# A change to a kernel

A Trainium2 kernel in raw Bass. Each change is traced through the code before it is run; then its result is given, and at the end why.

## The inputs

From the reference program:

~~~python
D_MODEL = 1024
BATCH = 1
SEQ = 512
DEPTH = 2
GRID_W = 64
NA_HEADS = 4
NA_HEAD_DIM = 64
NA_KH = 8
NA_KW = 16
NA_QB = 16
MLA_HEADS = 4
MLA_Q_LORA = 256
MLA_KV_LORA = 128
MLA_NOPE = 64
MLA_ROPE = 32
MLA_V = 64
GQA_HEADS = 8
GQA_KV_HEADS = 2
GQA_HEAD_DIM = 64
N_BRANCHES = 3
FFN_HIDDEN = -(-8 * D_MODEL // (3 * 256)) * 256
Q_BLOCK = 128
ROPE_THETA = 10000.0
AXIAL_THETA = 10000.0
NORM_EPS = 1e-6
N_MOD = 6
DEPTH_2 = 1
CHUNK = 64
EPS = 1e-6
D_A = D_MODEL
CONV_A = 3
D_B = D_MODEL
LRU_HEADS = 16
LRU_BW = D_B // LRU_HEADS
CONV_B = 4
LRU_C = 8.0
D_C = D_MODEL
RWKV_HEAD = 64
RWKV_HEADS = D_C // RWKV_HEAD
R_W = 64
R_A = 64
R_V = 32
R_G = 128
LNX_EPS = RWKV_HEAD * 1e-5
D_FF = 4 * D_MODEL
N_BRANCH = 3
COLS_A = 3 * D_A
COLS_B = 2 * D_B
COLS_GATE = N_BRANCH * D_MODEL
COLS_C = 3 * D_C + R_W + R_A + R_G
N_IN = COLS_A + COLS_B + COLS_GATE + COLS_C
_drawn_inputs = setup_inputs
def setup_inputs(seed=0):
    out = dict(first_inputs(seed))
    for name, value in second_inputs(seed + 1).items():
        if name != "x":
            out[name + "_2"] = value
    return out
def setup_inputs(seed=0):
    import zlib
    import numpy as np
    out = dict(_drawn_inputs(seed))
    spreads = {}
    factors = {'norm_mix_g': 5.019,
     'na_rpb': 4.078,
     'mla_q_norm_g': 8.0,
     'mla_kv_norm_g': 7.279,
     'gqa_q_norm_g': 8.0,
     'gqa_k_norm_g': 8.0,
     'merge_b_2': 8.0,
     'lru_conv_b_2': 8.0,
     'lru_ba_2': 172.362,
     'lru_bi_2': 64.0,
     'rwkv_w2_2': 8.0,
     'rwkv_a0_2': 5.005,
     'rwkv_a2_2': 4.858,
     'rwkv_lnx_g_2': 4.56,
     'rwkv_lnx_b_2': 33.58}
    for name, (base, spread) in spreads.items():
        noise = np.random.default_rng([zlib.crc32(name.encode()), seed]).standard_normal(out[name].shape)
        drawn = base * np.exp(spread * noise) if base else spread * noise
        out[name] = __import__('jax').numpy.asarray(drawn.astype(out[name].dtype))
    for name, factor in factors.items():
        out[name] = (out[name] * factor).astype(out[name].dtype)
    return out
~~~

## The kernel

This version passes the check below. Parts that the changes do not touch are left out, as marked.

~~~python
from contextlib import ExitStack, contextmanager
import numpy as np
import concourse.bass as bass
from concourse import mybir
ALU = mybir.AluOpType
ACT = mybir.ActivationFunctionType
AX_X = mybir.AxisListType.X
F32 = mybir.dt.float32
F32R = mybir.dt.float32r
P = 128
S = 512
D = 1024
KD = D // P
DEPTH = 2
GRID = 64
SKEW = 127 + GRID - 1
FFN = 2816
KF = FFN // P
NMOD = 6
# ... lines 20 to 24 left out
T_B2 = DEPTH * T_LAYER
# ... lines 26 to 34 left out
def att_products():
    prods, slots = [], []
    def slot(tile, col=0, cols=1024):
        slots.append((tile, col, cols))
    def add(kind, n, steps, last=True):
        prods.append((kind, n, steps, len(slots) - 1, last))
# ... lines 41 to 46 left out
    for n, t in enumerate(IN_ORDER):
# ... lines 48 to 68 left out
    return prods, slots
PRODS, SLOTS = att_products()
PIDX = {(kind, n): p for p, (kind, n, _, _, _) in enumerate(PRODS)}
# ... lines 72 to 76 left out
def ends():
    out, at = [], []
    for s in range(STEPS_ATT):
        for n, count in enumerate(fills(s)):
# ... lines 81 to 95 left out
R_LAYER = 6
# ... lines 97 to 100 left out
G_GU, G_DOWN = G_OUT + KD, G_OUT + KD + 2 * KF
G_LAYER = G_DOWN + 3 * KD
G_B2 = DEPTH * G_LAYER
def mix_products():
    at = {kind: n for n, kind in enumerate(("xb", "k", "v", "r", "small", "ca", "gb", "g0", "xa", "ba", "g1", "g2"))}
    prods, slots = [], [(T_B2, 0, 1024), (T_B2 + 1, 0, 1024)]
    def full(kind, m):
        slots.append((T_B2 + 2 + T_M * m + at[kind], 0, 1024))
        prods.append((kind, m, KD, len(slots) - 1, True))
    def small(kinds, m, col):
        slots.append((T_B2 + 2 + T_M * m + at["small"], col, 256))
        for kind in kinds:
            prods.append((kind, m, 1, len(slots) - 1, kind == kinds[-1]))
# ... lines 114 to 126 left out
    return prods, slots
MIX, MIX_SLOTS = mix_products()
MIDX = {(kind, m): p for p, (kind, m, *_) in enumerate(MIX)}
# ... lines 130 to 134 left out
P_DOWN = P_GU + 2 * KF
P_LAYER = P_DOWN + KD
P_B2 = DEPTH * P_LAYER
# ... lines 138 to 141 left out
N_ADA = DEPTH * NMOD * KD
N_FIRST = 2 * KD
def modulation():
    due, after, starts, done = {}, [], {}, 0
# ... lines 146 to 153 left out
    left = N_ADA - N_FIRST - sum(n for _, n, _ in places)
    places += [(("gu", j), left * (j + 1) // KF - left * j // KF, G_GU + 2 * j) for j in range(KF)]
    for place, n, slot in places:
        due[place] = n
        after += [slot + 3] * n
    assert len(after) == N_ADA - N_FIRST
    for n in range(1, len(after)):
        after[n] = max(after[n], after[n - 1])
        if n > 1 and after[n - 2] == after[n]:
            after[n] += 1
# ... lines 164 to 173 stand in the diff
def ring_source(g):
    if g >= G_OUT2:
        return T_OUT2 + g - G_OUT2, 0, 1024
    if g >= G_B2:
        return MIX_SLOTS[g - G_B2]
    l, n = divmod(g, G_LAYER)
    if n >= G_OUT:
        return T_LAYER * l + T_OUT + n - G_OUT, 0, 1024
    tile, col, cols = SLOTS[n]
    return T_LAYER * l + tile, col, cols
# ... lines 184 to 194 left out
RW.insert(RW.index("X3") + 1, "MT")
RW.insert(RW.index("X4") + 1, "GB")
RW.insert(RW.index("X5") + 1, "GK")
RW.insert(RW.index("GK") + 1, "T11")
COPIES = ["off", "vtok", "x6", "t6", "btok", "ktok"]
ACC, SC, PT, OB, SUM = 0, 2, 4, 6, 7
SH_M, SC_M, G_M, SH_F, SC_F, G_F = (KD * i for i in range(NMOD))
V_MIX, V_FFN, V_CQ, V_CKV, V_GQ, V_GK, V_LAYER = 0, 8, 16, 18, 19, 20, 21
HALF_SWAP = list(range(16, 32)) + list(range(16))
class Count:
    def __init__(self, const=0, terms=()):
        self.const, self.terms = const, tuple(terms)
    def __add__(self, n):
        return Count(self.const + n, self.terms)
    def __sub__(self, n):
        return self + -n
    def at(self, var, coef):
        return Count(self.const, self.terms + ((var, coef),))
    def half(self):
        assert all(c % 2 == 0 for _, c in self.terms)
        return Count(self.const // 2, ((v, c // 2) for v, c in self.terms))
    def mod(self, n):
        assert all(c % n == 0 for _, c in self.terms)
        return self.const % n
    def value(self):
        out = self.const
        for v, c in self.terms:
            out = v * c + out
        return out
# ... lines 224 to 245 left out
def three_passes(mm, out, w_hi, w_lo, r_hi, r_lo, first, last):
    mm(out, w_hi, r_hi, start=first, stop=False)
    mm(out, w_hi, r_lo, start=False, stop=False)
    return mm(out, w_lo, r_hi, start=False, stop=last)
def build(nc, x, c, weights, ada_b, vec1, rpb, vec2_in, vecx_in, tables1, out):
    dram_bias = nc.dram_tensor("bias_rows", (DEPTH * 4 * 15, 127), F32, kind="Internal")
    dram_toeplitz = nc.dram_tensor("bias_toeplitz", (DEPTH * 4, GRID, 15, SKEW), F32, kind="Internal")
    with ExitStack() as ctx:
# ... lines 254 to 257 left out
        ps = ctx.enter_context(nc.psum_tensor("ps", [P, 8, S], F32))
        xT = sb("xT", [P, KD, S])
# ... lines 260 to 273 left out
        with region:
            mod = sb("mod", [P, DEPTH * NMOD * KD], into=region)
            adab = sb("adab", [P, DEPTH * NMOD * KD], into=region)
            vl = sb("vl", [P, DEPTH * V_LAYER], into=region)
# ... lines 278 to 280 left out
            colmask = sb("colmask", [P, GRID], into=region)
            cs = sb("cs", [P, D], into=region)
            with ExitStack() as r:
                oT = sb("oT", [P, 2, 8, S], F32R, into=r)
                with ExitStack() as r2:
# ... lines 286 to 295 left out
                    with ExitStack() as r3:
                        bias = sb("bias", [P, 4, 14, GRID], into=r3)
# ... lines 298 to 302 left out
                act_f = sb("act_f", [P, 2, KF, S], F32R, into=r)
                tg = sb("tg", [P, 2, S], into=r)
            with ExitStack() as r:
                rows = sb("rows", [DEPTH * 60, 127], into=r)
                ctanh = sb("ctanh", [P, D], into=r)
# ... lines 308 to 348 left out
        s_rows = sem("s_rows")
        s_pad = sem("s_pad")
        s_bias = sem("s_bias")
# ... lines 352 to 363 left out
        h_ready, full_ready, h_rounded = sem("h_ready"), sem("full_ready"), sem("h_rounded")
# ... lines 365 to 373 left out
        vec_done, act_done = sem("vec_done"), sem("act_done")
# ... lines 375 to 377 left out
        def evacuated(eng, p):
            eng.wait_ge(bank_free[p.mod(2)], ((p - p.mod(2)).half() + C_BANK + 1).value())
        def mixed(eng, kind, m):
# ... lines 381 to 384 left out
            else:
                eng.wait_ge(part_ready, PARTS * DEPTH + sum(not x[4] for x in MIX[:p + 1]))
        def mix_bank(kind, m):
            return (P_MIX + MIDX[kind, m]) % 2
        def mix_freed(eng, kind, m):
            evacuated(eng, Count(P_MIX + MIDX[kind, m]))
        block = ctx.enter_context(nc.Block())
        @block.sync
        def _(sp):
            sp.dma_start(cs[:], c.broadcast_to([P, D])).then_inc(s_c, 16)
            for r, (what, n) in enumerate(RAW):
                if r == RING:
                    for dst, src in ((xT, x), (adab, ada_b), (vl, vec1), (tab, tables1["axial"]), (vecx, vecx_in),
                                     (tabm, tables1["rope"]), (colmask, tables1["colmask"]), (ident, tables1["ident"]),
                                     (blk, tables1["blk"])):
                        sp.dma_start(dst[:], src).then_inc(s_in, 16)
                if r >= RING:
                    before, number = RAW[r - RING]
# ... lines 403 to 410 left out
            sp.dma_start(out, xT[:]).then_inc(s_out, 16)
# ... lines 412 to 431 left out
        def _(act):
            A = nc.scalar.activation
            done = Steps(act, act_done, {}, passed)
            act.wait_ge(s_pad, 1)
            act.dma_start(rows[:, 48:79], rpb).then_inc(s_rows, 16)
            act.wait_ge(s_rows, 16)
            act.dma_start(dram_bias.ap(), rows[:]).then_inc(s_rows, 16)
            act.wait_ge(s_c, 16)
            A(ctanh[:], cs[:], ACT.Tanh, scale=0.5).then_inc(cs_tanh, 1)
            act.wait_ge(s_rows, 32)
            def toeplitz(l):
                for lh in range(4 * l, 4 * l + 4):
                    act.dma_start(bass.AP(dram_toeplitz, GRID * 15 * SKEW * lh, [[SKEW, 15], [15 * SKEW + 1, GRID], [1, 127]]),
                                  bass.AP(dram_bias, 127 * 15 * lh, [[127, 15], [0, GRID], [1, 127]])).then_inc(s_rows, 16)
            toeplitz(0)
            act.wait_ge(s_in, 16 * 9)
            def square(src, q):
                act.wait_ge(sq_used, (q + (1 - 2 + C_UNIT)).value())
                A(sq[:, q.mod(2), :], src, ACT.Square).then_inc(sq_ready, 1)
            def root(q, r, width, eps=0):
                act.wait_ge(sq_used, (q + (1 + C_UNIT)).value())
                act.wait_ge(root_used, (r + 1).value())
                A(rt, ps[:, SUM, :], ACT.Sqrt, bias=epsb[:, eps:eps + 1], scale=1.0 / width).then_inc(root_ready, 1)
            logs = []
            def inverse_root(q, r, width, eps=0):
                act.wait_ge(sq_used, (q + (1 + C_UNIT)).value())
                A(rt, ps[:, SUM, :], ACT.Ln, bias=epsb[:, eps:eps + 1], scale=1.0 / width).then_inc(log_ready, 1)
                logs.append(r)
                act.wait_ge(log_ready, len(logs))
                act.wait_ge(root_used, (r + 1).value())
                A(rs, rt, ACT.Exp, scale=-0.5).then_inc(root_ready, 1)
            def round_h(H, shift):
                for k in range(KD):
                    full = (tmp, hf)[k % 2]
                    act.wait_ge(full_ready, H + k + 1)
                    A(hR[:, 0, k, :], full, ACT.Identity, bias=lm[:, shift + k:shift + k + 1]).then_inc(h_rounded, 1)
            def norm(q, r, p):
                for k in range(KD):
# ... lines 470 to 488 stand in the diff
                        act.wait_ge(tile_used, TI + slot + 1)
                    else:
                        act.wait_ge(part_ready, PARTS * l + sum(not x[4] for x in PRODS[:p + 1]))
                def turn(j):
                    _, tile, _ = TURNS[j]
                    act.wait_ge(vt_turned, 5 * l + j + 1)
                    if 32 * l + 8 * (j // 3) > 0:
                        act.wait_ge(pv_done, 32 * l + 8 * (j // 3))
                    A(vt[:, tile].rearrange("p a n -> p (a n)"), ps[:, PT + j % 2, :], ACT.Copy).then_inc(vt_copied, 1)
                def evacuate(p):
                    kind, n = PRODS[p][:2]
                    bank = ACC + (PR + p) % 2
                    src, freed = ps[:, bank, :], bank_free[(PR + p) % 2]
# ... lines 502 to 504 left out
                    if kind == "in":
                        if n in NORMS:
                            square(src, Count(Q + KD + NORMS[n]))
                        gain = {10: V_GQ, 11: V_GQ, 12: V_GQ, 13: V_GQ, 6: V_CQ, 7: V_CQ + 1}.get(n)
                        scale = 0.125 if n in (0, 1) else 1.0 if gain is None else lvec[:, gain:gain + 1]
                        A(pj[:, n, :], src, ACT.Copy, scale=scale).then_inc(freed, 1)
# ... lines 511 to 514 left out
                    elif kind == "v":
                        A(pj[:, (8, 16)[n], :], src, ACT.Copy).then_inc(freed, 1)
                    else:
                        j = GATES.index((kind, n))
                        if j >= 2:
                            other, m = GATES[j - 2]
                            evacuated(act, Count(PR + PIDX[BRANCH_OF[other], m]))
                        A(sg[:, j % 2, :], src, ACT.Tanh, scale=0.5).then_inc(freed, 1)
                def roots(t):
                    q, r = Q + KD + NORMS[t], R + ROOT_OF[t]
                    if t in (14, 8):
                        root(Count(q), Count(r), 64 if t == 14 else 128)
                        return
                    act.wait_ge(sq_used, q + 1 + C_UNIT)
                    act.wait_ge(root_used, r + 1)
                    if t == 7:
                        A(rt[:, 0:8], ps[:, SUM, 0:8], ACT.Sqrt, bias=epsb[:, 0:1], scale=1.0 / 64)
                        A(rt[:, 8:12], ps[:, SUM, 8:12], ACT.Sqrt, bias=epsb[:, 0:1], scale=1.0 / 256).then_inc(root_ready, 1)
                    else:
# ... lines 534 to 539 stand in the diff
                    U = 64 * l + 2 * s
                    if s > 0:
                        for h in range(2):
                            u = U - 2 + h
                            act.wait_ge(p_turned, u + 1)
                            act.wait_ge(pv_done, 32 * l + s - 1) if l + s > 1 else None
                            A(pT[:, h].rearrange("p a n -> p (a n)"), ps[:, PT + h, :], ACT.Copy).then_inc(p_copied, 1)
                    if s == STEPS_ATT:
                        break
                    for h in range(2):
# ... lines 550 to 554 left out
                        A(ps[:, SC + h, :], ps[:, SC + h, :], ACT.Exp, bias=nmax[:, h:h + 1], scale=scale,
# ... lines 556 to 561 left out
                        for p, _ in ENDS[s - 1]:
                            if PRODS[p][0] == "in" and PRODS[p][1] in ROOT_LAST:
                                roots(PRODS[p][1])
                for p in range(MERGED, P_OUT):
                    evacuate(p)
                norm(Count(Q + 16), Count(R + 5), Count(PR + P_OUT))
                round_h(2 * KD * l + KD, SH_F)
                with done.loop("gu", KF // 2) as i:
                    for j in range(2):
# ... lines 571 to 576 stand in the diff
                evacuated(act, Count(P_B2 - KD + k))
                square(xT[:, k, :], q)
                act.wait_ge(sq_used, (q + C_UNIT).value())
                A(sq[:, 1, :], xT[:, k, :], ACT.Square, scale=vecx[:, X_F1 + k:X_F1 + k + 1]).then_inc(sq_ready, 1)
            act.wait_ge(sq_used, Q0 + KD + C_UNIT)
            act.wait_ge(root_used, R0)
            A(rt, ps[:, SUM, :], ACT.Ln, bias=epsb[:, 0:1], scale=1.0 / D).then_inc(log_ready, 1)
            logs.append(R0 - 1)
            act.wait_ge(log_ready, len(logs))
# ... lines 586 to 588 left out
            A(hf, hf, ACT.Ln, bias=epsb[:, 0:1], scale=1.0 / D).then_inc(log_ready, 1)
# ... lines 590 to 592 left out
            round_h(H0, 0)
            for dst, src in ((vec2[:], vec2_in), (lev[:], tables1["levels"][:, LEVELS + 2:LEVELS + 4, :]),
                             (cm[0:64], tables1["levels"][0:64, :, 0:64]), (cm[64:P], tables1["levels"][64:P, :, 64:P])):
                act.dma_start(dst, src).then_inc(s_in2, 16)
# ... lines 597 to 630 left out
            def copy(m, what, dst, src):
                act.wait_ge(mat_out, len(COPIES) * m + COPIES.index(what) + 1)
                A(dst, src, ACT.Copy).then_inc(mat_in, 1)
# ... lines 634 to 643 left out
            for m in range(KD):
# ... lines 645 to 647 left out
                take("w", m, e1[:, :, 0:P], ACT.Tanh, bias=vec(half2, W_W0), scale=0.5)
                take("a", m, aB[:], ACT.Tanh, bias=vec(half2, W_A0), scale=0.5)
# ... lines 650 to 664 left out
                take("g0", m, sg2[:, 0, :], ACT.Tanh, bias=vec(half2, W_MB), scale=0.5)
                take("wa", m, sg2[:, 1, :], ACT.Tanh, bias=vec(half2, W_BA), scale=0.5)
                take("wi", m, sg2[:, 2, :], ACT.Tanh, bias=vec(half2, W_BI), scale=0.5)
# ... lines 668 to 687 left out
                square(yB[:], Count(Q0 + 9 + 2 * m))
                act.wait_ge(igate_used, m + 1)
                take("g1", m, sg2[:, 2, :], ACT.Tanh, bias=vec(half2, W_MB + 1), scale=0.5)
                act.wait_ge(agate_used, m + 1)
                take("g2", m, sg2[:, 0, :], ACT.Tanh, bias=vec(half2, W_MB + 2), scale=0.5)
                inverse_root(Count(Q0 + 9 + 2 * m), Count(R0 + 2 + 2 * m), 64, 2)
# ... lines 694 to 698 left out
            norm(Count(Q1), Count(R1), Count(P_OUT2))
            round_h(H0 + KD, 0)
# ... lines 701 to 706 left out
            norm(Count(Q1 + KD), Count(R1 + 1), Count(P_MLP + 24 * 2 - KD))
        @block.tensor
        def _(pe):
            MM = nc.tensor.matmul
            def claim(p):
                b = p.mod(2)
                pe.wait_ge(bank_free[b], ((p - b).half() + C_BANK).value())
                return ACC + b
            def weight(slot, part, col, width=P, rows=P):
                return wR[0:rows, slot, part, col:col + width]
            def need_tile(t):
                pe.wait_ge(tile_ready, (t + 1).value())
                return t.mod(RING)
            def product(t, p, r_hi, r_lo):
                slot, bank = need_tile(t), claim(p)
                for k in range(KD):
                    mm = three_passes(MM, ps[:, bank, :], weight(slot, 0, k * P), weight(slot, 1, k * P),
                                      r_hi(k), r_lo(k), k == 0, k == KD - 1)
                mm.then_inc(tile_used, 1)
            def h_hi(k):
# ... lines 727 to 740 stand in the diff
                pe.wait_ge(acc_ready, n)
                MM(ps[:, SUM, :], ones[:], tmp, start=True, stop=False)
            def last_sums(q):
                pe.wait_ge(sq_ready, (q + KD).value())
                MM(ps[:, SUM, :], ones[:], sq[:, (q + (KD - 1)).mod(2), :], start=False, stop=True).then_inc(sq_used, 1)
            def sum_squares(q, r, n, ones_):
                pe.wait_ge(root_used, (r + 1).value())
                for k in range(n):
                    pe.wait_ge(sq_ready, (q + (k + 1)).value())
                    MM(ps[:, SUM, :], ones_[:], sq[:, (q + k).mod(2), :], start=(k == 0), stop=(k == n - 1)
                       ).then_inc(sq_used, 1)
            def steps_of(t, p, ks, r_hi, r_lo, signal, col=0, width=P):
                slot, bank = need_tile(Count(t)), claim(Count(p))
                for n, k in enumerate(ks):
                    c = col + n * width if signal is tile_used or len(ks) > 1 else col
                    mm = three_passes(MM, ps[0:width, bank, :], weight(slot, 0, c, width), weight(slot, 1, c, width),
# ... lines 757 to 764 left out
            for l in range(DEPTH):
                Q, R, PR, TI = 24 * l, R_LAYER * l, P_LAYER * l, G_LAYER * l
                H = 2 * KD * l
                if l == 0:
                    sum_squares(Count(Q), Count(R), KD, ones)
                else:
                    last_sums(Count(Q))
                def dense(first, end):
                    for p in range(first, end):
                        kind, n, _, slot, last = PRODS[p]
                        t, signal = TI + slot, tile_used if last else part_ready
                        if kind == "in":
                            yield from steps_of(t, PR + p, range(KD), h_hi, h_lo, signal)
                        elif kind in ("ga", "gb", "gc"):
                            yield from steps_of(t, PR + p, range(KD), h_hi, h_lo, signal)
                        elif kind == "q":
                            pe.wait_ge(lat_ready, 3 * l + 3)
                            slot_, bank = need_tile(Count(t)), claim(Count(PR + p))
                            for k in range(2):
                                col = k * 192 + (n % 2) * 96
                                mm = three_passes(MM, ps[0:96, bank, :], weight(slot_, 0, col, 96), weight(slot_, 1, col, 96),
# ... lines 786 to 789 left out
                        elif kind == "k":
                            slot_, bank = need_tile(Count(t)), claim(Count(PR + p))
                            col = 64 * (n % 2)
                            three_passes(MM, ps[0:64, bank, :], weight(slot_, 0, col, 64), weight(slot_, 1, col, 64),
                                         oT[:, 0, 7, :], oT[:, 1, 7, :], True, True).then_inc(signal, 1)
                            yield
                        elif kind == "v":
                            slot_, bank = need_tile(Count(t)), claim(Count(PR + p))
                            three_passes(MM, ps[:, bank, :], weight(slot_, 0, n * P), weight(slot_, 1, n * P),
                                         oT[:, 0, 7, :], oT[:, 1, 7, :], True, True).then_inc(signal, 1)
                            yield
                        else:
                            pe.wait_ge(ot_used, 32 * l + {"na": GQA, "gqa": MLA, "mla": STEPS_ATT}[kind])
                            ks = {"na": (0, 1), "gqa": (4, 5, 6, 7), "mla": (2, 3)}[kind]
                            yield from steps_of(t, PR + p, ks, o_hi, o_lo, signal)
                def turn(j):
                    _, _, tile = TURNS[j]
                    evacuated(pe, Count(PR + {4: 0, 5: 1, 15: PIDX["in", 15], 8: PIDX["v", 0], 16: PIDX["v", 1]}[tile]))
# ... lines 808 to 813 left out
                def sum_tile(t):
                    q = Count(Q + KD + NORMS[t])
                    pe.wait_ge(root_ready, R + ROOT_OF[t])
                    pe.wait_ge(sq_ready, (q + 1).value())
                    src = sq[:, q.mod(2), :]
                    if t not in COMPACT:
                        MM(ps[:, SUM, :], (blk if t == 14 else ones)[:], src, start=True, stop=True).then_inc(sq_used, 1)
# ... lines 821 to 824 left out
                    for b in range(4):
                        out, cols = ps[:, SUM, col + n * b:col + n * b + n], slice(b * P, (b + 1) * P)
                        if t == 7:
                            MM(out, sq[:, (q - 1).mod(2), cols], ones[:, 0:1], start=True, stop=False)
                            mm = MM(out, src[:, cols], ones[:, 0:1], start=False, stop=True)
                        else:
                            mm = MM(out, src[:, cols], blk[:, 0:P:64], start=True, stop=True)
                    mm.then_inc(sq_used, 2 if t == 7 else 1)
                def scores(s):
                    b = s % 4
                    if s == NA:
                        evacuated(pe, Count(PR + 4))
                        evacuated(pe, Count(PR + 5))
                    elif GQA <= s < MLA and b == 0:
                        pe.wait_ge(rope_ready, 5 * l + (s - GQA) // 4 + 2)
                    elif s >= MLA and b == 0:
                        pe.wait_ge(mla_ready, 2 * l + (s - MLA) // 4 + 1)
                        for h in range(4):
                            evacuated(pe, Count(PR + PIDX["k", h]))
                    for h in range(2):
# ... lines 845 to 853 left out
                        MM(ps[:, SC + h, :], q, k, start=True, stop=True).then_inc(scores_ready, 1)
# ... lines 855 to 864 left out
                def times_v(s):
                    if 32 * l + s:
                        pe.wait_ge(ot_used, 32 * l + s)
                    pe.wait_ge(p_copied, 64 * l + 2 * s + 2)
                    tile = s // 4 if s < GQA else 2 if s < MLA else (s - MLA) // 4
                    for kb in range(4):
                        for h in range(2):
                            mm = MM(ps[64 * h:64 * h + 64, OB, 0:P], vt[:, tile, kb, 64 * h:64 * h + 64], pT[:, h, kb, :],
                                    start=(kb == 0), stop=(kb == 3))
                    mm.then_inc(pv_done, 1)
                work_left = dense(2, P_OUT)
# ... lines 876 to 882 stand in the diff
                        turn(p - 2)
                for s in range(STEPS_ATT):
                    f1, f2, f3 = fills(s)
                    scores(s)
                    if s:
                        turn_probs(s - 1)
                    fill(f1)
                    if s:
                        times_v(s - 1)
# ... lines 892 to 904 left out
                for u in range(KD):
                    slot, bank = need_tile(Count(TI + G_OUT + u)), claim(Count(PR + P_OUT + u))
                    for k in range(KD):
                        if u == KD - 1 and k == KD - 1:
                            first_sums(R + 5, 2 * l + 1)
                        if u == 0:
                            pe.wait_ge(mg_ready, KD * l + k + 2)
                        mm = three_passes(MM, ps[:, bank, :], weight(slot, 0, k * P), weight(slot, 1, k * P),
                                          mg[:, 0, k, :], mg[:, 1, k, :], k == 0, k == KD - 1)
                    mm.then_inc(tile_used, 1)
                last_sums(Count(Q + 16))
                pair_of_products((TI + G_GU, TI + G_GU + 1), PR + P_GU, H + KD)
                for u in range(2, 4):
                    product(Count(TI + G_GU + u), Count(PR + P_GU + u), h_hi, h_lo)
                pe.sem_inc(passed, 1)
                with pe.Fori(1, KF // 2) as i:
                    for u in range(4):
                        product(Count(TI + G_GU + u).at(i, 4), Count(PR + P_GU + u).at(i, 4), h_hi, h_lo)
                for u in range(KD):
                    bank = claim(Count(PR + P_DOWN + u))
                    for t in range(3):
                        if u == 0:
                            pe.wait_ge(act_ready, min(8 * t + 8, KF) + C_UNIT + KF * l)
                        slot = need_tile(Count(TI + G_DOWN + 3 * u + t))
                        for k in range(8 * t, min(8 * t + 8, KF)):
                            col = (k - 8 * t) * P
                            if u == KD - 1 and k == KF - 1:
                                first_sums(R_LAYER * (l + 1), 2 * (l + 1))
                                if l == DEPTH - 1:
                                    MM(ps[:, OB, :], ones[:], hf, start=True, stop=False)
                            mm = three_passes(MM, ps[:, bank, :], weight(slot, 0, col), weight(slot, 1, col),
                                              act_f[:, 0, k, :], act_f[:, 1, k, :], k == 0, k == KF - 1)
                        mm.then_inc(tile_used, 1)
            Q0, R0, H0 = 24 * DEPTH + KD, R_LAYER * DEPTH + 1, 2 * KD * DEPTH
            for j, bank in enumerate((SUM, OB)):
                pe.wait_ge(sq_ready, Q0 + KD - 1 + j)
                MM(ps[:, bank, :], ones[:], sq[:, j, :], start=False, stop=True).then_inc(sq_used, 1)
            pair_of_products((G_B2, G_B2 + 1), P_B2, H0)
            def mix_dense():
                for p, (kind, m, _, slot, last) in enumerate(MIX):
                    t, signal = G_B2 + slot, tile_used if last else part_ready
                    if kind in ("w", "a", "g", "wa", "wi"):
                        lo_, hi_, col, src = {"w": (0, 64, 0, xaR), "a": (64, P, 0, xaR), "g": (0, P, 1, xgR),
                                              "wa": (0, P, 0, uR), "wi": (0, P, 1, uR)}[kind]
                        slot_, bank = need_tile(Count(t)), claim(Count(P_MIX + p))
# ... lines 950 to 954 left out
                        three_passes(MM, ps[:, bank, :], w[0], w[1], src[lo_:hi_, 0, :], src[lo_:hi_, 1, :], True, True
                                     ).then_inc(signal, 1)
                        yield
                    else:
                        yield from steps_of(t, P_MIX + p, range(KD), h_hi, h_lo, signal)
# ... lines 960 to 970 left out
            def sum_tile(q, r):
                pe.wait_ge(root_ready, r)
                pe.wait_ge(sq_ready, q + 1)
                MM(ps[:, SUM, :], blk[:], sq[:, q % 2, :], start=True, stop=True).then_inc(sq_used, 1)
# ... lines 975 to 978 left out
            def blocks_of(left, right, bank):
                for cc in range(CH):
                    for half in range(2):
                        at = cc * P + 64 * half
                        for h in range(2):
                            rows_ = slice(64 * h, 64 * h + 64)
                            mm = MM(ps[64 * half:64 * half + 64, bank + h, 64 * cc:64 * cc + 64], left[rows_, at:at + 64],
                                    right[rows_, at:at + 64], start=True, stop=True)
                return mm
            def pairs(bank, left, right, halves=2):
                for cc in range(CH):
                    for h in range(2):
                        for half in range(halves):
                            rows_ = slice(64 * half, 64 * half + 64)
                            mm = MM(ps[rows_, bank, 256 * h + 64 * cc:256 * h + 64 * cc + 64], left[rows_, h, cc, :],
                                    right[rows_, h, cc, :], start=True, stop=True)
                return mm
            def whole(left, right):
                for cc in range(CH):
                    cols = slice(cc * P, (cc + 1) * P)
                    for h in range(2):
                        rows_ = slice(64 * h, 64 * h + 64)
                        mm = MM(ps[:, 5 + h, cols], left[rows_, cols], right[rows_, cols], start=True, stop=True)
                return mm
            def turn_tokens(bank, src):
                for cc in range(CH):
                    mm = nc.tensor.transpose(ps[:, bank, cc * P:(cc + 1) * P], src[:, cc * P:(cc + 1) * P], ident[:])
# ... lines 1006 to 1008 left out
            for m in range(KD):
# ... lines 1010 to 1015 left out
                for lv in range(1, LEVELS):
# ... lines 1017 to 1031 left out
                    elif lv == 2:
                        pe.wait_ge(yc_ready, m) if m else None
                        for cc in range(CH):
                            for h in range(2):
                                rows_ = slice(64 * h, 64 * h + 64)
                                mm = MM(ps[0:64, 5 + h, 64 * cc:64 * cc + 64], aB[rows_, cc * P:cc * P + 64],
# ... lines 1038 to 1042 left out
                        MM(ps[:, SUM, :], blk[:], bnB[:], start=True, stop=True).then_inc(bn_sum, 1)
# ... lines 1044 to 1053 left out
                for cc in range(CH):
                    for h in range(2):
                        mm = MM(ps[64:P, 2, 256 * h + 64 * cc:256 * h + 64 * cc + 64], off[0:64, h, cc, :], tt[0:64, 0, h, cc, :],
# ... lines 1057 to 1061 left out
                for cc in range(CH):
                    for h in range(2):
                        mm = MM(ps[0:64, 3, 256 * h + 64 * cc:256 * h + 64 * cc + 64], off[64:P, h, cc, :], mats["TT"][64:P, h, cc, 64:P],
# ... lines 1065 to 1071 left out
                for cc in range(CH):
                    old, cols = state[:, cc % 2, :], slice(cc * P, (cc + 1) * P)
                    for h in range(2):
                        mm = MM(ps[:, 2 + h, 0:64], mats["MT"][:, h, cc, :], vtok[:, cc, 64 * h:64 * h + 64], start=True,
# ... lines 1076 to 1078 left out
                    else:
                        pe.wait_ge(st_sb, 3 * m + cc)
                        for h in range(2):
                            rows_ = slice(64 * h, 64 * h + 64)
                            mm = MM(ps[:, 2 + h, 0:64], kkB[rows_, cols], old[rows_, :], start=False, stop=True)
                        mm.then_inc(u_psum, 1)
                    for h in range(2):
                        rows_ = slice(64 * h, 64 * h + 64)
                        if cc < CH - 1:
                            MM(ps[rows_, 6, 0:64], ktok[:, cc, rows_], vtok[:, cc, rows_], start=True, stop=False)
                    fill(1)
                    pe.wait_ge(u_sb, CH * m + cc + 1)
                    for h in range(2):
                        mm = MM(ps[:, 4, 64 * h:64 * h + 64], mats["TT"][:, h, cc, :], us[:, h, :], start=True, stop=True)
                    mm.then_inc(sa_psum, 1)
                    for h in range(2):
                        rows_ = slice(64 * h, 64 * h + 64)
                        MM(ps[rows_, 5, cols], vtok[:, cc, rows_], mats["GK"][:, h, cc, :], start=True, stop=False)
                        if cc:
                            MM(ps[rows_, 5, cols], old[rows_, :], rB[rows_, cols], start=False, stop=False)
                    fill(1)
                    pe.wait_ge(sa_sb, CH * m + cc + 1)
                    if cc < CH - 1:
                        for h in range(2):
                            rows_ = slice(64 * h, 64 * h + 64)
                            mm = MM(ps[rows_, 6, 0:64], btok[:, cc, rows_], sas[:, h, :], start=False, stop=True)
                        mm.then_inc(st_psum, 1)
                    for h in range(2):
                        rows_ = slice(64 * h, 64 * h + 64)
                        mm = MM(ps[rows_, 5, cols], sas[:, h, :], mats["GB"][:, h, cc, :], start=False, stop=True)
# ... lines 1109 to 1113 left out
                MM(ps[:, 6, :], blk[:], yB[:], start=True, stop=True).then_inc(mean_ready, 1)
# ... lines 1115 to 1120 left out
            def merge_steps(u, slot, bank, ks):
                for k in ks:
                    mm = three_passes(MM, ps[:, bank, :], weight(slot, 0, k * P), weight(slot, 1, k * P),
# ... lines 1124 to 1126 left out
            first = [(need_tile(Count(G_OUT2 + u)), claim(Count(P_OUT2 + u))) for u in range(2)]
# ... lines 1128 to 1133 left out
            for u in range(2, KD):
                slot, bank = need_tile(Count(G_OUT2 + u)), claim(Count(P_OUT2 + u))
                merge_steps(u, slot, bank, range(KD - 1))
                if u == KD - 1:
                    first_sums(R1, 2 * DEPTH + 1)
                merge_steps(u, slot, bank, range(KD - 1, KD)).then_inc(tile_used, 1)
            last_sums(Count(Q1))
            for hh in range(2):
                pair_of_products((G_MLP + 32 * hh, G_MLP + 32 * hh + 1), P_MLP + 24 * hh, H0 + KD)
                for u in range(2, 4):
                    product(Count(G_MLP + 32 * hh + u), Count(P_MLP + 24 * hh + u), h_hi, h_lo)
                pe.sem_inc(passed, 1)
                with pe.Fori(1, 4) as i:
                    for u in range(4):
                        product(Count(G_MLP + 32 * hh + u).at(i, 4), Count(P_MLP + 24 * hh + u).at(i, 4), h_hi, h_lo)
                for u in range(KD):
                        bank = claim(Count(P_MLP + 24 * hh + 16 + u))
                        for t in range(2):
                            if u == 0:
                                pe.wait_ge(mlp_ready, 8 * t + 8 + C_UNIT + 16 * hh)
                            slot = need_tile(Count(G_MLP + 32 * hh + 16 + 2 * u + t))
                            for k in range(8):
                                if hh and u == KD - 1 and t and k == 7:
                                    first_sums(R1 + 1, 2 * DEPTH + 2)
                                mm = three_passes(MM, ps[:, bank, :], weight(slot, 0, k * P), weight(slot, 1, k * P),
# ... lines 1159 to 1162 left out
        def _(dve):
            V = nc.vector
            v = Steps(dve, vec_done, STEPS, passed)
# ... lines 1166 to 1171 left out
            V.memset(rows[:], 0.0).then_inc(s_pad, 1)
            v(V.memset(ones[:], 1.0))
            for j, e in enumerate((EPS, 0.0, LNX_EPS)):
# ... lines 1175 to 1177 left out
                else:
                    ins.then_inc(s_pad, 1)
# ... lines 1180 to 1192 left out
            rows_done = modulate(0, N_FIRST)
# ... lines 1194 to 1212 left out
            def norm(H, scale, shift, inv=None):
                for k in range(KD + 1):
                    if k < KD:
                        if k >= 2:
                            dve.wait_ge(h_ready, H + k - 1)
                        V.scalar_tensor_tensor((tmp, hf)[k % 2], xT[:, k, :], gs[:, scale, k:k + 1], rs if inv is None else inv,
                                               ALU.mult, ALU.mult).then_inc(full_ready, 1)
                    if k == KD - 1:
                        dve.wait_ge(full_ready, H + KD)
                        dve.sem_inc(root_used, 1)
                    if k:
                        dve.wait_ge(h_rounded, H + k)
                        V.scalar_tensor_tensor(hR[:, 1, k - 1, :], (tmp, hf)[(k - 1) % 2], lm[:, shift + k - 1:shift + k], hR[:, 0, k - 1, :],
                                               ALU.add, ALU.subtract).then_inc(h_ready, 1)
            def residual(t, p, m, gate):
                dve.wait_ge(tile_used, (t + 1).value())
                xm = xT[:, m, :]
# ... lines 1230 to 1242 left out
            for l in range(DEPTH):
                Q, R, PR, TI = 24 * l, R_LAYER * l, P_LAYER * l, G_LAYER * l
                H = 2 * KD * l
                v(V.tensor_copy(lvec[:], vl[:, l * V_LAYER:(l + 1) * V_LAYER]))
                v.sync()
                take_modulation(l, 0, N_FIRST)
                take_gain(0, SC_M, V_MIX)
                take_root(Count(R))
                norm(H, 0, SH_M)
                dve.wait_ge(s_bias, 128 * l + 128)
                bv = bias[:].rearrange("p h j n -> p (h j) n")
                v(V.tensor_tensor(bv, bv, colmask[:].unsqueeze(1).broadcast_to([P, 56, GRID]), ALU.add))
                v.sync()
                def ended(p):
                    dve.wait_ge(tile_used, TI + PRODS[p][3] + 1)
                def post(p):
                    kind, m = PRODS[p][:2]
                    gate = GATES.index((GATE_OF[kind], m))
                    evacuated(dve, Count(PR + PIDX[GATE_OF[kind], m]))
                    ended(p)
                    b = (PR + p) % 2
# ... lines 1264 to 1269 left out
                    evacuated(dve, Count(PR + p))
# ... lines 1271 to 1280 left out
                def rope(t):
                    evacuated(dve, Count(PR + PIDX["in", t]))
# ... lines 1283 to 1290 left out
                def latent(t, dst):
                    evacuated(dve, Count(PR + PIDX["in", t]))
                    split(oT[:, 0, dst, :], oT[:, 1, dst, :], tmp if t == 8 else pj[:, t, :], lat_ready)
                def gk_root():
                    take_reciprocal(Count(R + 1))
                    evacuated(dve, Count(PR + PIDX["in", 14]))
                    v(V.scalar_tensor_tensor(pj[:, 14, :], pj[:, 14, :], lvec[:, V_GK:V_GK + 1], rs, ALU.mult, ALU.mult))
                    v.sync()
                def ckv_root():
                    take_reciprocal(Count(R + 2))
                    evacuated(dve, Count(PR + PIDX["in", 8]))
                    v(V.scalar_tensor_tensor(tmp, pj[:, 8, :], lvec[:, V_CKV:V_CKV + 1], rs, ALU.mult, ALU.mult))
                    v.sync()
                def q_root(r, at, end, factors):
                    dve.wait_ge(root_ready, R + r + 1)
                    V.reciprocal(rq[:, at:end], rt[:, at:end]).then_inc(root_used, 1)
                    dve.wait_ge(root_used, R + r + 2)
# ... lines 1308 to 1310 left out
                def kr_rope():
                    evacuated(dve, Count(PR + PIDX["in", 9]))
# ... lines 1313 to 1323 left out
                def q_rope(h):
                    evacuated(dve, Count(PR + PIDX["q", h]))
# ... lines 1326 to 1365 left out
                def maxima(s):
                    b = s % 4
                    for h in range(2):
                        u, src = 64 * l + 2 * s + h, ps[:, SC + h, :]
                        dve.wait_ge(scores_ready, u + 1)
                        if s < GQA:
                            bb = bias[:, 2 * (s // 4) + h, 6 - 2 * b:14 - 2 * b, :].rearrange("p j n -> p (j n)")
                            dve.sem_inc(passed, 1)
                            v(V.tensor_tensor_reduce(src, src, bb, 1.0, -3e38, ALU.add, ALU.max, accum_out=top[:, h:h + 1]))
                            v.sync()
                            V.tensor_scalar(nmax[:, h:h + 1], top[:, h:h + 1], -1.0, None, ALU.mult).then_inc(max_ready, 1)
                        else:
                            scale = (rq[:, (0, 12, 20, 28)[(s - GQA) // 4] + 2 * b + h:][:, 0:1] if s < MLA else rq[:, 8 + b:9 + b])
                            v(V.tensor_reduce(top[:, h:h + 1], src, AX_X, ALU.max, negate=True))
# ... lines 1380 to 1419 left out
                take_modulation(l, N_FIRST, NMOD * KD)
                take_gain(1, SC_F, V_FFN)
                for u in range(KD):
                    residual(Count(TI + G_OUT + u), Count(PR + P_OUT + u), u, G_M)
                    if u < KD - 1:
                        add_square(Count(Q + 16), u)
                for k in range(KD):
                    evacuated(dve, Count(PR + P_OUT + k))
                take_root(Count(R + 5))
                norm(H + KD, 1, SH_F)
                dve.wait_ge(h_ready, H + 2 * KD)
                for j in range(KF):
                    t, p = Count(TI + G_GU + 2 * j), Count(PR + P_GU + 2 * j)
                    dve.wait_ge(up_tanh, j + 1 + KF * l)
                    V.scalar_tensor_tensor(tmp, tg[:, j % 2, :], 1.0, ps[:, ACC, :], ALU.add, ALU.mult).then_inc(bank_free[0], 1)
                    evacuated(dve, p)
                    dve.wait_ge(tile_used, (t + 2).value())
                    V.scalar_tensor_tensor(hf, ps[:, ACC + 1, :], 0.5, tmp, ALU.mult, ALU.mult).then_inc(bank_free[1], 1)
                    evacuated(dve, p + 1)
# ... lines 1439 to 1442 left out
                def add_both(k):
                    for j, sum_ in enumerate((tmp, hf)):
                        q = Q + 24 + 2 * k + j
# ... lines 1446 to 1451 left out
                    dve.wait_ge(sq_used, Q + 24 + 2 * k + 2 + C_UNIT)
                    if k == KD - 2:
                        dve.sem_inc(acc_ready, 1)
                for u in range(KD):
                    residual(Count(TI + G_DOWN + 3 * u + 2), Count(PR + P_DOWN + u), u, G_F)
                    if u < KD - 1 and l < DEPTH - 1:
                        add_square(Count(Q + 24), u)
                    elif u < KD - 1:
                        add_both(u)
                for k in range(KD):
                    evacuated(dve, Count(PR + P_DOWN + k))
            Q0, R0, H0 = 24 * DEPTH + KD, R_LAYER * DEPTH + 1, 2 * KD * DEPTH
# ... lines 1464 to 1475 left out
            norm(H0, 0, 0, rt)
# ... lines 1477 to 1510 left out
            for j, dst in enumerate((kB, vB)):
                evacuated(dve, Count(P_B2 + j))
# ... lines 1513 to 1523 left out
            for k in range(KD):
                v(STT(xT[:, k, :], xT[:, k, :], vecx[:, X_F1 + k:X_F1 + k + 1], rs, ALU.mult, ALU.mult))
            v.sync()
            dve.sem_inc(root_used, 1)
            def masked(m, what, dst, src, mask, signal=True):
                dve.wait_ge(mat_ready, len(RW) * m + RW.index(what) + 1)
                ins = TT(dst, src, mask, ALU.mult)
# ... lines 1531 to 1537 left out
            def whole_mask(m, what, n):
                src = ps[:, 5:7, :].rearrange("p h (a n) -> p (h a) n", n=P)
                masked(m, what, eight(mats[what][:]), src, lev[:, n, :].unsqueeze(1).broadcast_to([P, 8, P]))
# ... lines 1541 to 1573 left out
            for m in range(KD):
# ... lines 1575 to 1610 left out
                for half in range(2):
                    rows_ = slice(64 * half, 64 * half + 64)
                    both = tt[rows_].rearrange("p t h a n -> p (t h a) n")
                    ins = TT(both, both, ident[rows_, 64 * half:64 * half + 64].unsqueeze(1).broadcast_to([64, 16, 64]), ALU.add)
                    if half:
# ... lines 1616 to 1622 left out
                for lv in range(1, LEVELS):
# ... lines 1624 to 1641 left out
                    src = ps[:, 3:5, :].rearrange("p t (b n) -> p t b n", n=64)
                    both = tt[:].rearrange("p t h a n -> p t (h a) n")
                    if lv < LEVELS - 1:
                        dve.wait_ge(mat_ready, len(RW) * m + RW.index("T%d" % lv) + 1)
                        TT(both, src, both, ALU.add).then_inc(mat_used, 1)
                    else:
                        dve.wait_ge(mat_ready, len(RW) * m + RW.index("T11") + 1)
                        TT(both[0:64, 0], src[0:64, 0], both[0:64, 0], ALU.add).then_inc(mat_used, 1)
                        dve.wait_ge(mat_ready, len(RW) * m + RW.index("T%d" % lv) + 1)
                        full = eight(mats["TT"][:])
                        v(TT(full[0:64, :, 0:64], src[0:64, 1], both[0:64, 1], ALU.add))
                        TT(full[64:P, :, 64:P], src[64:P, 1], both[64:P, 1], ALU.add).then_inc(mat_used, 1)
# ... lines 1654 to 1733 left out
            def plain_residual(t, p, m_):
                dve.wait_ge(tile_used, (t + 1).value())
                xm = xT[:, bass.ds(m_, 1), :].rearrange("p a n -> p (a n)") if not isinstance(m_, int) else xT[:, m_, :]
# ... lines 1737 to 1742 left out
            for k in range(KD):
                evacuated(dve, Count(P_OUT2 + k))
            take_root(Count(R1))
            norm(H0 + KD, 1, 0)
            v.sync()
            dve.wait_ge(h_ready, H0 + 2 * KD)
            for hh in range(2):
                with v.loop("mlp1", 4) as i:
                    for u in range(4):
# ... lines 1752 to 1754 left out
                        evacuated(dve, p)
# ... lines 1756 to 1765 left out
            for k in range(KD):
                STT(xT[:, k, :], xT[:, k, :], vecx[:, X_FIN + k:X_FIN + k + 1], rs, ALU.mult, ALU.mult).then_inc(fin_ready, 1)
# ... lines 1768 to 1828 left out
def constants(np):
# ... lines 1830 to 1839 left out
    half = np.arange(P) // 64
# ... lines 1841 to 1878 left out
~~~

## The check

Each version is built for the chip and then run in the instruction-level simulator with its race detector on. The run must end, and the outputs must be finite and agree with the reference within bounds. A version can fail by a data race, a semaphore race, a deadlock, NaN or inf, wrong values, a read of memory that it has not written, or a refusal by the build. The simulator fills memory that was never written with NaN and refuses most reads of bytes that still belong to an earlier tile.

## Change 1, to the kernel above

~~~diff
--- before.py
+++ after.py
@@ -164,10 +164,9 @@
     return due, after
 DUE, AFTER = modulation()
 RAW = [("mod", j) for j in range(N_FIRST)]
-RAW.insert(N_FIRST - 1, ("tile", 1))
-RAW.insert(N_FIRST - 3, ("tile", 0))
+RAW.insert(N_FIRST - 2, ("tile", 0))
 for g_ in range(G_USED):
-    if g_ > 1:
+    if g_:
         RAW.append(("tile", g_))
     RAW += [("mod", N_FIRST + n) for n, after_ in enumerate(AFTER) if after_ == g_]
 RAW_AT = {what: r for r, what in enumerate(RAW)}
@@ -470,19 +469,20 @@
                     evacuated(act, p + k)
                     square(xT[:, k, :], q + k)
                 inverse_root(q + (KD - 1), r, D)
+            def load_bias(l):
+                act.wait_ge(s_rows, 32 + 64 * (l + 1))
+                for h in range(4):
+                    for half in range(2):
+                        src = dram_toeplitz.ap()[l * 4 + h, :, 1 - half:15 - half, GRID - 1:127]
+                        act.dma_start(bias[64 * half:64 * half + 64, h], src).then_inc(s_bias, 16)
             act.wait_ge(s_pad, 2)
             act.wait_ge(vec_done, 3)
             for l in range(DEPTH):
                 Q, R, PR, TI = 24 * l, R_LAYER * l, P_LAYER * l, G_LAYER * l
                 norm(Count(Q), Count(R), Count(PR - KD))
+                if l == 0:
+                    load_bias(l)
                 round_h(2 * KD * l, SH_M)
-                act.wait_ge(s_rows, 32 + 64 * (l + 1))
-                for half in range(2):
-                    for h in range(4):
-                        src = dram_toeplitz.ap()[l * 4 + h, :, 1 - half:15 - half, GRID - 1:127]
-                        act.dma_start(bias[64 * half:64 * half + 64, h], src).then_inc(s_bias, 16)
-                if l == 0:
-                    toeplitz(1)
                 def ended(p):
                     slot, last = PRODS[p][3:]
                     if last:
@@ -534,6 +534,8 @@
                         A(rt[:, 12:36], ps[:, SUM, 12:36], ACT.Sqrt, bias=epsb[:, 0:1], scale=1.0 / 64).then_inc(root_ready, 1)
                 for p in range(FIRST):
                     evacuate(p)
+                    if l and p == 1:
+                        load_bias(l)
                     if p in (2, 3):
                         turn(p - 2)
                 for s in range(STEPS_ATT + 1):
@@ -571,6 +573,8 @@
                         act.wait_ge(act_ready, Count(j - 2 + C_UNIT + 1 + KF * l).at(i, 2).value())
                         act.wait_ge(tile_used, Count(TI + G_GU + 2 * j + 1).at(i, 4).value())
                         A(tg[:, j, :], ps[:, ACC, :], ACT.Tanh, scale=0.5).then_inc(up_tanh, 1)
+                if l == 0:
+                    toeplitz(1)
             Q0, R0, H0 = 24 * DEPTH + KD, R_LAYER * DEPTH + 1, 2 * KD * DEPTH
             for k in range(KD):
                 q = Count(Q0 - KD + 2 * k)
@@ -727,14 +731,19 @@
                 return hR[:, 0, k, :]
             def h_lo(k):
                 return hR[:, 1, k, :]
-            def pair_of_products(ts, p, H):
-                slots, banks = [need_tile(Count(t)) for t in ts], [claim(Count(p + j)) for j in range(2)]
-                for k in range(KD):
-                    pe.wait_ge(h_ready, H + k + 1)
-                    for j in range(2):
-                        mm = three_passes(MM, ps[:, banks[j], :], weight(slots[j], 0, k * P), weight(slots[j], 1, k * P),
-                                          h_hi(k), h_lo(k), k == 0, k == KD - 1)
-                        if k == KD - 1:
+            def pair_of_products(ts, p, H, lead=0):
+                slots, banks = {}, {}
+                for k in range(KD + lead):
+                    for j, kj in enumerate((k, k - lead)):
+                        if not 0 <= kj < KD:
+                            continue
+                        if kj == 0:
+                            slots[j], banks[j] = need_tile(Count(ts[j])), claim(Count(p + j))
+                        if j == 0:
+                            pe.wait_ge(h_ready, H + k + 1)
+                        mm = three_passes(MM, ps[:, banks[j], :], weight(slots[j], 0, kj * P), weight(slots[j], 1, kj * P),
+                                          h_hi(kj), h_lo(kj), kj == 0, kj == KD - 1)
+                        if kj == KD - 1:
                             mm.then_inc(tile_used, 1)
             def first_sums(r, n):
                 pe.wait_ge(root_used, r + 1)
@@ -876,7 +885,7 @@
                 def fill(n):
                     for _ in range(n):
                         next(work_left, None)
-                pair_of_products((TI, TI + 1), PR, H)
+                pair_of_products((TI, TI + 1), PR, H, 0 if l else 4)
                 for p in range(2, FIRST):
                     fill(8)
                     if p < 4:
~~~

### Trace

1. The hunks in order.
 - RAW: `("tile", 1)` is no longer inserted before the last first-modulation entry. `("tile", 0)` goes in at index 14 instead of 13, and tile 1 comes from the loop (`if g_:`). This touches the raw-load order, the ring `RING` and `RAW_AT`.
 - Scalar queue: the bias load becomes `load_bias(l)`. For l=0 it runs between `norm` and `round_h`, and its loop order is now h outer, half inner. It touches `bias`, `s_rows`, `s_bias`, `dram_toeplitz`.
 - For l=1, `load_bias` runs after `evacuate(1)`.
 - `toeplitz(1)` moves from the start of layer 0 to after layer 0's "gu" loop.
 - PE: `pair_of_products` gains `lead`. Slots and banks are claimed lazily, and layer 0 uses lead 4.

2. RAW order. N_FIRST = 2*8 = 16. Before: inserting tile 1 at 15 and then tile 0 at 13 gave mod0..12, tile0, mod13, mod14, tile1, mod15. After: mod0..13, tile0, mod14, mod15, then `for g_ in range(G_USED)`. At g_=0 nothing is appended except mods whose after is 0; at g_=1 tile 1 is appended. Tiles still appear in order 0, 1, 2, and each appears once. Mods are in order too. Does any `after_` equal 0 or 1? `after += [slot + 3] * n` gives at least 3 for slot 0 and above; the unseen lines 146-153 could differ, but the order stays sound either way.

3. Is raw order tied to a constant elsewhere? `rows_done = modulate(0, N_FIRST)` is on the vector side, and the lines after it are left out (1194-1212). The splitting of tiles into `wR` and the modulation of mods presumably walk RAW. If the vector engine handles mods and another engine splits tiles, the SP queue waits `before, number = RAW[r - RING]` for the earlier user. With tile 1 after mod15, does mod15 depend on tile 1? No. Does tile 1 depend on a release that needs mod15? The earlier entry's consumer is `RAW[r - RING]`, which lies earlier in the order. Tile 1 was at raw index 16 and is now at 17, so mod15 moves from 17 to 16. The total through tile 1 is 18 in both versions, so entries from index 18 on are unchanged.

4. Could the tile splitter hardcode where tiles fall among mods? `RAW_AT` is a dictionary keyed by `("tile", g)`, which follows the change. The lines that use it are left out, and nothing printed fixes the positions.

5. PE, `pair_of_products(ts, p, H, 4)` for layer 0. Trip k=0: j=0, kj=0, need_tile(0), claim(p), wait h_ready H+1, matmul start. j=1, kj=-4: skipped. k=3: only j=0. k=4: j=0 uses kj=4 after h_ready H+5; j=1 uses kj=0, waits tile 1 and claims p+1, then reads `h_hi(0)`, ready since H+1. k=7: j=0 kj=7, `start` false, stop true, tile_used +1; j=1 kj=3. k=8..11: j=0 has kj=8..11, which fails `0 <= kj < KD`; j=1 runs kj=4..7, all of it ready since h_ready H+8. At k=11 tile_used +1. Both chains are full, and the tile_used increments occur in order 0, 1. For lead 0: at k=0 j=0 claims, waits and multiplies, then j=1 claims. The waits are merely later than before; `p` and `p+1` are distinct banks 0 and 1 (ACC=0). Two accumulation groups in different banks do not share bits, as the Trainium skill's PSUM page ties the zero region to one 2 KiB bank.

6. Does any waiter demand both banks' results together? For tile 0, `ended(0)` waits tile_used TI+slot+1 = 1, which now arrives before product 1 completes. Scalar evacuates bank 0 while PE writes bank 1. Distinct banks, so no collision. tile_used is incremented by completed matmuls in program order.

7. Lead 0 and the interleaved claim: could claim of bank 1 after a matmul into bank 0 deadlock? In pair_of_products for gu, bank 1 was freed by evacuating earlier products, whose evacuators do not wait on this product. The same holds at `P_MLP` and `P_B2`.

8. Scalar, layer 0: `norm` issues `square`s, then `inverse_root`, then `load_bias(0)`: waits `s_rows >= 32+64 = 96`. toeplitz(0) issued 4 DMAs of 16, so 32+64 = 96 is exactly all. s_rows increments before 96: 16, 32 and four of 16. With toeplitz(1) later there is no other incrementer, so 96 means all landed. In layer 1 the wait is 32+128 = 160, satisfied by toeplitz(1), issued after the layer 0 gu loop and before `load_bias(1)` in the same queue. No deadlock.

9. In the old code, toeplitz(1) was issued after the wait for 96. Now it is issued after the same wait too, so the counts cannot mix. Its source `dram_bias` was complete at 32, and its target `dram_toeplitz` rows 4-7 are disjoint from rows 0-3 read by load_bias(0).

10. `bias` overwriting in layer 1. Region: `bias` lives in r3 inside r2 inside r; `act_f` and `tg` sit after r2 closes, so `act_f` may alias `bias`. The stack aliasing is deliberate: `act_f = [P,2,22,512]` f32r is 90112 bytes and overlays r2's space, including bias. So load_bias(1) must follow the last read of act_f by layer 0's down products. Previously it followed `norm(... PR-KD)` and `round_h(...)` for l=1; `norm` waits `evacuated(act, p+k)` of the down products, meaning all PE reads of act_f are complete through the last down product. Now it is later still, after evacuate(1). Safe against act_f.

11. Layer 0's load_bias: does it now precede something that `round_h` used to provide? `rows` and `ctanh` are early-region tensors: `with ExitStack() as r: rows, ctanh` reuse the space of the first r. Thus bias may lie over `rows`, `ctanh`, the raw buffers' early users and others in lines 308-348. `rows` is at the region offset after cs, where oT is (oT = 2*8*512*4 = 32768 bytes). rows takes 508 bytes and ctanh 4096, so both fall in oT. Bias comes after oT plus r2's tensors (lines 286-295). Other tensors in lines 308-348 are not shown. Before, round_h at l=0 waited `full_ready` H+k+1, hence the vector engine had done take_root and the norm, after all modulate work.

12. Is that a loss for the moved load? What ordering remains at load_bias(0): `act.wait_ge(vec_done, 3)`, the squares' evacuations, sq_used from PE, and in `inverse_root` `root_used >= r+1`, then s_rows 96. If a modulation scratch tensor of the third region (for instance a product buffer of the vector engine over `cs`) overlapped `bias`, the DMA would race with modulate. Modulation during layer 0 continues through `take_modulation` later in layer 0 (mods N_FIRST onward run throughout the layers, as `due` has attention places), so modulation scratch must be live beside bias and cannot alias it. The `cs` tensor itself sits outside r. Only startup tensors remain, such as `rows` and `ctanh`, both small and fitting in oT's range.

13. Where `ctanh` is last read: by the vector engine making `cs`, before modulate, and rows by s_rows. Their bytes are at most about 4.6 KiB above the base of r, well below 32768. Lines 308-348 may add further tensors in that block; they are unseen.

14. Vector side of bias: `dve.wait_ge(s_bias, 128*l+128)` after `norm(H, 0, SH_M)` for layer l, followed by the colmask add. 8 DMAs of 16 = 128 per layer. For l=1, load_bias(1) is issued after `evacuate(1)`. Question: does evacuate(0) or evacuate(1) of layer 1, or anything before it, need the vector engine to pass that wait? evacuate(p) waits `ended`: tile_used or part_ready from PE products 0 and 1, and `square` for n in NORMS waits on sq_used. Products 0 and 1 need h_ready 16*l+1..8, given by the vector `norm` before the bias wait, and tiles 0 and 1 in `wR`.

15. Who splits the tiles? If the vector engine wrote `wR` in its own stream after this point, a cycle would form. Line 412-431 and 1156-1256 are partly hidden, but `tile_ready` is not touched in any printed vector line; layer 0's tiles flow at `claim` pace with DVE only adding modulations in `due` places. The tile for layer 1 was queued in RAW; mods are interleaved as `("mod", ...)` after slots. A raw ring stalls if a mod entry waits for the vector engine at a due place later than the bias wait. `places` end with layer-0 "gu" places (`G_GU + 2*j` has no layer offset), so all mods are due by layer 0's end; none separates layer 1's tiles 0 and 1.

16. Does evacuate(1) wait for banks or squares tied to the vector engine? Products 0, 1 by the scale line `n in (0, 1)` and the turn table (4: 0, 5: 1) appear to be "in" tiles; PR+0 and PR+1 are evacuated as products for tiles 4 and 5 (`{4: 0, 5: 1}`). Tiles 4 and 5 are turned into vt and are not in the gains set; NORMS membership is unlikely as ROOT tests name 7, 14, 8 and 6. Lines 502-504 are left out; any wait there on pj release refers to layer-0 uses. Then `A(pj[:, n, :], ...)` increments bank_free. No wait on DVE.

17. The claims for layer 1's products: claim(PR) needs the down products' evacuation by DVE `residual`, which precedes the bias wait. PE then proceeds. No cycle.

18. Layer 1's DMA writes `bias` while attention of layer 0 is long finished, and DVE maxima of layer 0 read bias earlier; ordered through the scalar waits on down evacuations. The loop reordering of h and half only permutes disjoint destinations.

19. Layer 0 load: bias wait in DVE after norm; `norm` at DVE needs h_rounded from `round_h`, which scalar issues after load_bias. load_bias waits s_rows 96 only, given by scalar's own DMAs. No cycle, though it can delay.

20. toeplitz(1) after `with done.loop(...)`: it stands at indent after the loop under `if l == 0`, executed once. Its DMAs sit outside the loop, and its s_rows is not reset in anything printed.

21. Weighing. No fault follows from printed lines. The riskiest access is the early `bias` fill in layer 0 over reused region bytes, closed by ctanh and rows lying inside oT's 32 KiB, with 308-348 unseen. Second is layer 1's `bias` fill over act_f, closed by `evacuated(act, p + k)` in `norm`. The forecast is a pass.

Verdict before the run: it passes the check (chance of passing: 77 in 100).

### Result

The version passed the check. It also gave the right result on a Trainium2 chip.

## Why change 1 passed

A near version read memory that it had not written, or went out of bounds:

~~~text
RuntimeError: Attempt to read data for sbuf tensor act_f (id: 40) accessed memory that's potentially conflicting with
  - bias (line 254, 
~~~

From that version to this one:

~~~diff
--- before.py
+++ after.py
@@ -472,6 +472,6 @@
             def load_bias(l):
                 act.wait_ge(s_rows, 32 + 64 * (l + 1))
-                for half in range(2):
-                    for h in range(4):
+                for h in range(4):
+                    for half in range(2):
                         src = dram_toeplitz.ap()[l * 4 + h, :, 1 - half:15 - half, GRID - 1:127]
                         act.dma_start(bias[64 * half:64 * half + 64, h], src).then_inc(s_bias, 16)
@@ -480,10 +480,5 @@
             for l in range(DEPTH):
                 Q, R, PR, TI = 24 * l, R_LAYER * l, P_LAYER * l, G_LAYER * l
-                for k in range(KD):
-                    evacuated(act, Count(PR - KD + k))
-                    square(xT[:, k, :], Count(Q + k))
-                    if l and k == 3:
-                        load_bias(l)
-                inverse_root(Count(Q + KD - 1), Count(R), D)
+                norm(Count(Q), Count(R), Count(PR - KD))
                 if l == 0:
                     load_bias(l)
@@ -540,4 +535,6 @@
                 for p in range(FIRST):
                     evacuate(p)
+                    if l and p == 1:
+                        load_bias(l)
                     if p in (2, 3):
                         turn(p - 2)
~~~

The easiest break was layer 1's refill of `bias`. `bias` sits in `r3` within `r2`, while `act_f` is declared after `r2` closes, so the two reuse space. Layer 0's down products read `act_f[:, 0, k, :]` and `act_f[:, 1, k, :]` in every one of their eight products.

The near version put `if l and k == 3: load_bias(l)` inside its copy of the norm loop. Only down products 0 to 3 were then known evacuated, and products 4 to 7 could still have `act_f` to read. The message names exactly a read of `act_f` against `bias`. The count of products left comes from the code, since the message is cut short.

This version calls `norm(Count(Q), Count(R), Count(PR - KD))`, whose loop runs `evacuated(act, p + k)` for all k to 7, and then `load_bias(l)` after `evacuate(1)` of layer 1. A down product is evacuated only once its last matmul is done, so no read of `act_f` remains. Before the change the load also followed `norm`.

The deciding rule is the message's: the simulator refuses most reads, as the earlier tile, of bytes taken over by a later tile and not written again as the earlier one since. The near version on a chip: not run; wrong `act_f` data is likely.

The trace in hindsight. The forecast was right. Step 10 decided it: "load_bias(1) must follow the last read of act_f", closed by the eight waits in `norm`. Its "may alias" is confirmed by the near version's message. Step 21 ranked this second, behind the layer 0 fill.

Step 16 is false in "ROOT tests name 7, 14, 8 and 6": the printed tests in `roots` are `t in (14, 8)` and `t == 7`; 6 appears in the gain table. It also takes products 0 and 1 partly from `n in (0, 1)`, where n is a tile number; `{4: 0, 5: 1}` is the sound evidence. Step 11 is false in "after all modulate work": the printed call before the layers is `modulate(0, N_FIRST)`, 16 of the 96 entries of `N_ADA`. Step 12's "throughout the layers" conflicts with step 15, which rightly reads the last `places` as layer 0's "gu" places.

Steps 3, 4, 12, 13, 15 and 16 rested partly on left-out lines. The pass settles their doubts on raw order, startup aliasing and the layer 1 wait cycle for this program.

To carry over. When a DMA load into a buffer is moved earlier, find which other tensor shares its space through nested scopes, and check that the waits before the new place cover that tensor's last read, not only some of the products that read it.
